# A change to a kernel

A Trainium2 kernel in raw Bass. Each change is traced through the code before it is run; then its result is given, and at the end why.

## The inputs

From the reference program:

~~~python
D_MODEL = 1024
BATCH = 1
SEQ = 512
DEPTH = 2
CHUNK = 64
N_A_LAYERS = DEPTH // 2
N_B_LAYERS = DEPTH - N_A_LAYERS
RWKV_HEAD = 64
RWKV_HEADS = D_MODEL // RWKV_HEAD
DECAY_LORA = 64
A_LORA = 64
GATE_LORA = 160
LNX_EPS = 64e-5
DA_HEAD_DIM = 64
DA_HEADS = D_MODEL // (2 * DA_HEAD_DIM)
DA_V_DIM = 2 * DA_HEAD_DIM
ROPE_DIM = DA_HEAD_DIM // 4
ROPE_THETA = 500000.0
Q_BLOCK = 128
SUBLN_EPS = 1e-5
D_FF = ((8 * D_MODEL + 3 * 256 - 1) // (3 * 256)) * 256
NORM_EPS = 1e-6
MIX_WIDTH = D_MODEL
BRANCH = MIX_WIDTH // 2
GLA_HEADS = 4
GLA_DK = BRANCH // 2 // GLA_HEADS
GLA_DV = BRANCH // GLA_HEADS
GLA_RANK = 16
GLA_TAU = 16.0
GLA_CHUNK = 64
SGU_GROUPS = 4
SGU_CHUNK = 128
SGU_CH = BRANCH // SGU_GROUPS
RET_HEADS = 4
RET_DK = BRANCH // 2 // RET_HEADS
RET_DV = BRANCH // RET_HEADS
RET_CHUNK = 128
ROPE_BASE = 10000.0
POOL_WINDOWS = (2, 4, 8, 16)
POOL_CH = BRANCH // len(POOL_WINDOWS)
DN_ALPHA = (2 * DEPTH) ** 0.25
DN_BETA = (8 * DEPTH) ** -0.25
LN_EPS = 1e-5
def setup_inputs(seed=0):
    out = dict(first_inputs(seed))
    for name, value in second_inputs(seed + 1).items():
        if name != "x":
            out[name + "_2"] = value
    return out
def setup_inputs(seed=0):
    import zlib
    import numpy as np
    out = dict(_drawn_inputs(seed))
    spreads = {}
    factors = {'rw_w1': 3.249,
     'rw_w2': 3.244,
     'rw_lnx_w': 3.751,
     'kv_g': 3.315,
     'k_norm_g': 5.156,
     'da_q_norm_g': 4.976,
     'da_lam_q2': 3.169,
     'da_subln_g': 5.336,
     'l0_b_a_2': 8.0,
     'l0_gla_norm_g_2': 3.67,
     'l0_sgu_ln_g_2': 8.0,
     'l0_sgu_ln_b_2': 31.238,
     'l0_b_s_2': 3.28,
     'l1_ret_norm_g_2': 3.806,
     'l1_pool_scale_2': 8.0,
     'l1_ln_b_2': 2.806}
    for name, (base, spread) in spreads.items():
        noise = np.random.default_rng([zlib.crc32(name.encode()), seed]).standard_normal(out[name].shape)
        drawn = base * np.exp(spread * noise) if base else spread * noise
        out[name] = __import__('jax').numpy.asarray(drawn.astype(out[name].dtype))
    for name, factor in factors.items():
        out[name] = (out[name] * factor).astype(out[name].dtype)
    return out
~~~

## The kernel

This version passes the check below. Parts that the changes do not touch are left out, as marked.

~~~python
from contextlib import ExitStack
import numpy as np
import concourse.bass as bass
from concourse import mybir
F32 = mybir.dt.float32
F32R = mybir.dt.float32r
BF16 = mybir.dt.bfloat16
I32 = mybir.dt.int32
ALU = mybir.AluOpType
ACT = mybir.ActivationFunctionType
AX = mybir.AxisListType
P = 128
S = 512
D = 1024
KT = D // P
TT = S // P
F = 2816
FT = F // P
HEADS, HN = 16, 64
# ... lines 20 to 23 left out
EXPW = float(np.exp(-0.5))
# ... lines 25 to 36 left out
NCST = C_ORDER + 16
# ... lines 38 to 148 left out
def make_plan():
# ... lines 150 to 171 left out
    for n, c in (("oq", 1), ("ok", 1), ("ov", 2), ("op", 2), ("ogd", 2), ("ogc", 2)):
# ... lines 173 to 207 left out
        self.before = {}
        self.user = {}
    def add(self, key, banks, eng):
        banks = (banks,) if isinstance(banks, int) else tuple(banks)
        self.n[eng] += 1
        self.info[key] = (banks, eng, len(self.order), self.n[eng])
        self.before[key] = [self.user[b] for b in banks if b in self.user]
        for b in banks:
            self.user[b] = ("job", key)
        self.order.append(key)
# ... lines 218 to 275 left out
ODD_BESIDE = ("op", "ogd", "ogc")
ODD_AT = {0: (("rt", 0),), 1: (("rt", 1),), 3: (("rt", 2),), 4: (("rt", 3),), 8: (("ks", 0),),
# ... lines 278 to 302 left out
TAIL = ([("X", NCH - 2)] + units_of_out(0, 1) + [("U", NCH - 2), ("center", 2)] + units_of_out(1, 3)
        + [("W", 1), ("SY", NCH - 2), ("spread", 2), ("scale", 2), ("bv", 3), ("YS", NCH - 2), ("yt", 2, 0)]
        + units_of_out(3, 5) + [("X", NCH - 1), ("yt", 2, 1)] + units_of_out(5, 6) + [("U", NCH - 1)]
        + units_of_out(6, 8) + [("Oe", 0), ("W", 2), ("SY", NCH - 1), ("YS", NCH - 1), ("vb", 3)])
END = (units_of_out(8, 16) + [("center", 3), ("spread", 3), ("yh", 2), ("W", 3), ("scale", 3), ("Oe", 1)]
       + units_of_out(16, 18) + [("yt", 3), ("yh", 3)] + units_of_out(18, 24))
def core_slots(tt):
# ... lines 310 to 324 left out
    for name in ("start", "X0", "N0", "center", "U0", "T0", "SY0", "N1", "spread", "YS0", "scale", "T1", "bv", "bt", "yt",
                 "N2", "X1", "T2", "U1", "N3", "SY1", "T3", "YS1", "vb", "N4", "Ak", "T4", "Rb", "T5", "bonT", "AV", "Rk",
                 "kt"):
        if not tt and name in BONUS_AFTER:
# ... lines 329 to 335 left out
        elif name in ("center", "spread", "scale", "yt") and tt >= 2:
# ... lines 337 to 345 left out
        if not tt and name in gates:
            out += [("G", gates[name])]
    return out
def make_jobs():
# ... lines 350 to 366 left out
    for tt in range(TT + 2):
# ... lines 368 to 475 left out
    j.step("oq")
    j.step("ok")
    for k in range(KT):
        j.add(("xT", 1, k), 4 + k % 2, "D")
    for n in ("ov", "op", "ogd", "ogc"):
        j.step(n)
    for n in range(48):
        for what, i in ODD_AT.get(n, ()):
# ... lines 484 to 486 left out
            elif what == "rt":
# ... lines 488 to 492 left out
            elif what in ("rmean", "rrb"):
                j.add((what, i), 6 + i % 2, "D")
            elif what == "sq" and i == 3:
                j.add(("rvar",), 4, "A")
    j.step("oo")
    for i in range(4):
        j.add(("gb", i), 4 + i, "D")
    return j
NDMA = {"g1": 1, "elr": 1}
def raw_count(n):
    return sum(NDMA.get(PL.slots[q][0], 2) for q in range(n % 2, n + 1, 2))
def regions(n, t):
    name = PL.slots[n][0]
    v = t[:, :].rearrange("p (k c) -> p k c", k=8)
# ... lines 507 to 519 left out
def build(nc, t, out):
    JB = make_jobs()
    ctx = ExitStack()
    with ctx:
# ... lines 524 to 538 left out
        def sem(name):
            return ctx.enter_context(nc.semaphore(name))
        x = sb("x", [P, KT, S])
        xf = sb("xf", [P, 2, S])
        rt = sb("rt", [P, S])
        cst = sb("cst", [P, NCST])
# ... lines 545 to 550 left out
        yshift, ymean, rstd = sb("yshift", [P, TT]), sb("ymean", [P, TT]), sb("rstd", [P, TT])
        ybias, ypart = sb("ybias", [P, TT]), sb("ypart", [P, TT])
# ... lines 553 to 571 left out
        a_ = here(arena + size([P, KT, S + 1], F32))
        prow = [a_("prow0", [P, P]), a_("prow1", [NROWS_B, P])]
        heads_f = a_("heads_f", [P, D])
        a_ = here(arena)
# ... lines 576 to 600 left out
        mixk = [rt, here(midf_at + size([P, len(CORE_MASKS), CH], F32))("mixk", [P, S])]
# ... lines 602 to 630 left out
        a_ = here(arena)
# ... lines 632 to 634 left out
        a_ = here(arena)
# ... lines 636 to 649 left out
        a_ = here(arena)
# ... lines 651 to 675 left out
        a_ = here(arena)
        omix = a_("omix", [P, KT, S])
        oqk = a_("oqk", [P, 4, S])
        ov = a_("ov", [P, TT, S])
        ogc = a_("ogc", [P, 4, S])
        ogd = a_("ogd", [P, 4, S])
# ... lines 682 to 688 left out
        pool16 = a_("pool16", [P, 16])
        wpl = a_("wpl", [P, 4, P])
        on_hi = a_("on_hi", [P, S], F32R)
        on_lo = a_("on_lo", [P, S], F32R)
        assert a_.spot[0] <= (end - 5 * size([P, S], F32)) // 32 * 32, (a_.spot[0] - end) / 2048
# ... lines 694 to 699 stand in the diff
        x_in = [sem(f"x_in{i}") for i in range(4)]
        heads_in = sem("heads_in")
        keep_in = sem("keep_in")
        lvl_in = sem("lvl_in")
        raw_full = [sem("raw_full0"), sem("raw_full1")]
# ... lines 705 to 708 left out
        job_done = sem("job_done")
# ... lines 710 to 752 left out
        pad_p = sem("pad_p")
        sv_ready = sem("sv_ready")
        gate_p = sem("gate_p")
        mix_a = sem("mix_a")
# ... lines 757 to 762 stand in the diff
        rot_done = sem("rot_done")
        r_state = sem("r_state")
        win_p, win_d = sem("win_p"), sem("win_d")
        omix_a = sem("omix_a")
        def bank(i, n=S):
            return psum[:, i, 0:n]
        def job_banks(key):
            return tuple(b % 8 for b in JB.info[key][0])
        def wait_done(eng, key):
            eng.wait_ge(job_done, JB.info[key][2] + 1)
# ... lines 773 to 788 left out
        def pcol(name, i=0, rows=slice(0, P)):
            return pv[rows, PV[name] + i:PV[name] + i + 1]
        def c_(name, n=P, o=0):
            return cst[:, CST[name] + o:CST[name] + o + n]
# ... lines 793 to 835 left out
        def token_rows(tt, k0=0, k1=KT):
            return x[:, k0:k1, P * tt:P * tt + P]
# ... lines 838 to 846 left out
        def _(sp):
            def weight_src(n):
# ... lines 849 to 852 left out
                inner = {"eq": ("l0_w_in_2", 0), "ek": ("l0_w_in_2", 256), "ev": ("l0_w_in_2", 512),
                         "ega": ("l0_w_in_2", 1024), "eu": ("l0_w_in_2", 1552), "esv": ("l0_w_in_2", 2064),
                         "egb": ("l0_w_in_2", 2576), "oq": ("l1_w_in_2", 0), "ok": ("l1_w_in_2", 256),
                         "ov": ("l1_w_in_2", 512), "ogc": ("l1_w_in_2", 1024), "op": ("l1_w_in_2", 1536),
                         "ogd": ("l1_w_in_2", 2048)}
# ... lines 858 to 875 left out
            def fill(n):
                if n >= 2:
                    sp.wait_ge(lo_ready, n - 1)
                for dst, src in weight_src(n):
                    sp.dma_start(dst, src).then_inc(raw_full[n % 2], 16)
# ... lines 881 to 883 left out
            def fill_ffn(layer):
                n0 = PL.first_slot[f"gu{layer}"]
                src = t["ffn_w_gu"][layer].rearrange("(k p) (g c) -> p k g c", p=P, g=2)
                with sp.Fori(0, FT // 2) as i:
                    for j in range(2):
                        sp.wait_ge(lo_ready, n0 + j - 1 + 2 * i)
                        d3 = wv(weight_raw[(n0 + j) % 2])
                        for g in range(2):
                            sp.dma_start(d3[:, :, P * g:P * g + P],
# ... lines 893 to 896 left out
                with sp.Fori(0, 2) as i:
                    for j in range(6):
                        sp.wait_ge(lo_ready, n0 + j - 1 + 6 * i)
                        ks = 8 if j % 3 < 2 else 6
                        for k0, k1 in ((0, 4), (4, ks)):
                            sp.dma_start(wv(weight_raw[(n0 + j) % 2])[:, k0:k1, :],
# ... lines 903 to 905 left out
            def fill_rows(i, rows):
                r = 0
                for name, n in rows:
                    src = t[name]
                    if name in ("k_norm_g", "da_q_norm_g"):
                        src = src if len(src.shape) == 1 else src[0]
                        for half in range(2):
                            sp.dma_start(prow[i][r:r + 1, 64 * half:64 * half + 64],
                                         src.rearrange("(a b) -> a b", a=1)).then_inc(rows_in[i], 16)
                    else:
                        dims = " ".join("abc"[:len(src.shape)])
                        flat = src.rearrange(f"{dims} -> ({dims})") if len(src.shape) > 1 else src
                        sp.dma_start(prow[i][r:r + n, :], flat.rearrange("(r c) -> r c", c=P)).then_inc(rows_in[i], 16)
                    r += n
            sp.dma_start(c_("ident"), t["c_main"][:, CST["ident"]:CST["ident"] + P]).then_inc(ident_in, 16)
            for i in range(4):
                sp.dma_start(xtok[:, :, 256 * i:256 * i + 256],
# ... lines 923 to 926 left out
            for i, name in enumerate(("da_lam_q1", "da_lam_k1", "da_lam_q2", "da_lam_k2")):
                sp.dma_start(lamr[0:1, 64 * i:64 * i + 64], t[name]).then_inc(lam_in, 16)
            fill(1)
            for i, name in enumerate(("rw_w1", "rw_a1")):
                sp.dma_start(first_raw[:, :, 64 * i:64 * i + 64], t[name][0].rearrange("(k p) c -> p k c", p=P)
                             ).then_inc(lora_in[0], 16)
            sp.dma_start(cst[:, P:NCST], t["c_main"][:, P:NCST]).then_inc(cst_in, 16)
            fill_rows(1, ROWS_B)
            sp.dma_start(heads_f[:, :], t["c_heads"]).then_inc(heads_in, 16)
            sp.dma_start(keep[:, :], t["c_keep"]).then_inc(keep_in, 16)
            wait_done(sp, ("xh", KT - 1))
            for i, name in enumerate(("rw_w2", "rw_a2")):
                sp.dma_start(second_raw[halves(i), :], t[name][0]).then_inc(lora_in[1], 16)
# ... lines 940 to 943 left out
            sp.wait_ge(mid_l, 2)
            sp.dma_start(lvl[:, :, :], t["c_levels"].rearrange("p (n c) -> p n c", c=CH)).then_inc(lvl_in, 16)
            fill_product("g2")
            wait_job(sp, ("T", TT - 1, 0, 1))
            fill(OUT_SLOT)
            wait_job(sp, ("AV", TT - 1))
# ... lines 950 to 953 left out
            wait_product(sp, "dn0")
            sp.dma_start(rope[:, :, :], t["c_rope"].rearrange("p (a s) -> p a s", a=2)).then_inc(rope_in, 16)
# ... lines 956 to 960 left out
            wait_product(sp, "dn1")
            sp.dma_start(keep_e[:, :], t["c_keep"]).then_inc(small_in, 16)
            sp.dma_start(wa2[:, :], t["l0_w_a2_2"]).then_inc(small_in, 16)
            sp.dma_start(ws[:, :, :], t["l0_w_s_2"].rearrange("g t s -> t g s")).then_inc(small_in, 16)
            sp.dma_start(bsr[0:1, :], t["l0_b_s_2"].rearrange("(a g) t -> a (g t)", a=1)).then_inc(small_in, 16)
            for name in ("elr", "ev", "esv", "eu", "egb", "ega", "eo"):
                fill_product(name)
            fill_product("oq")
            fill_product("ok")
            wait_product(sp, "eo")
            sp.dma_start(posi[:, :], t["positions_2"].to_broadcast([P, S])).then_inc(pos_in, 16)
            sp.dma_start(cret[:, :], t["c_ret"]).then_inc(odd_in, 16)
            sp.dma_start(wpl[:, :, :], t["l1_w_pool_2"].rearrange("g c d -> c g d")).then_inc(odd_in, 16)
            for name in ("ov", "op", "ogd", "ogc", "oo"):
                fill_product(name)
            wait_job(sp, ("rrb", 3))
            for i, name in enumerate(("l1_ln_g_2", "l1_ln_b_2")):
                src = t[name]
                dims = " ".join("abc"[:len(src.shape)])
# ... lines 980 to 986 stand in the diff
        @block.gpsimd
        def _(pool):
            seq = [0]
            def link(ins):
                seq[0] += 1
                ins.then_inc(pool_seq, 1)
                pool.wait_ge(pool_seq, seq[0])
# ... lines 994 to 1004 left out
            def low_product(name):
                for i in range(sum(1 for q in PL.slots if q[0] == name)):
                    low(PL.first_slot[name] + i)
# ... lines 1008 to 1026 left out
            for name in ("r", "g1", "v", "g2"):
                low_product(name)
# ... lines 1029 to 1053 left out
            for name in ("q", "kk", "kv", "ao"):
                low_product(name)
            low_ffn(1)
            low(PL.first_slot["eq"], cut=False)
            for name in ("ek", "elr", "ev", "esv", "eu", "egb", "ega"):
                low_product(name)
            wait_product(pool, "egb")
# ... lines 1061 to 1069 stand in the diff
            link(pool.memset(psh[:, :, 0:PAD], 0.0))
            wait_product(pool, "op")
            for g in range(4):
                if g >= 1:
                    pool.wait_ge(win_d, g)
# ... lines 1075 to 1079 left out
                                             src[:, PAD - sh:PAD - sh + S], ALU.add)
                    if i < g:
                        link(ins)
                    src = dst
                ins.then_inc(win_p, 1)
# ... lines 1085 to 1090 stand in the diff
            def link(ins):
                seq[0] += 1
                ins.then_inc(act_seq, 1)
                act.wait_ge(act_seq, seq[0])
            def ffn(layer):
# ... lines 1096 to 1139 left out
            def mix_first(v, mu, k):
                i = 8 * v + k
                if v == 0:
                    if k % 2 == 0:
                        empty(("xh", k), h_sb[:, k, 1:S + 1], scale=pcol("g_mix", k))
# ... lines 1145 to 1149 left out
                act.activation(mixed_at(k), h_sb[:, k, 1:S + 1], ACT.Copy,
                               scale=omu[:, 8 * mu + k:8 * mu + k + 1]).then_inc(mix_half, 1)
# ... lines 1152 to 1160 left out
            def norm_squares(i, v=None, early=None):
# ... lines 1162 to 1172 left out
                act.activation(rt[:, :], bank(6), ACT.Sqrt, bias=cst[:, C_EPS6:C_EPS6 + 1],
                               scale=1.0 / D).then_inc(job_a, 1)
# ... lines 1175 to 1193 left out
            def layer_norm(n):
# ... lines 1195 to 1199 left out
                for p in range(2):
                    k0, k1 = ((0, 6), (6, 8))[p]
                    for tt in range(TT):
                        if p == 0 and tt:
                            act.wait_ge(ln_sq, 2 * TT * n + tt)
                        elif p:
                            act.wait_ge(ln_sq, 2 * TT * n + TT)
                            act.wait_ge(ln_x, TT * n + tt + 1)
# ... lines 1208 to 1215 stand in the diff
                        act.activation(token_rows(tt), token_rows(tt), ACT.Identity, bias=ybias[:, tt:tt + 1],
                                       scale=rstd[:, tt:tt + 1]).then_inc(ln_za, 1)
                    for k in range(KT):
                        empty(("xF", k), x[:, k, :], ACT.Identity, bias=pcol("l0_ln_b_2", k),
                              scale=pcol("l0_ln_g_2", k))
                        wait_job(act, ("xF", k))
                        x_high1(XV["odd"], k, x)
                        if k == 5:
                            next_slot(PL.first["oq"])
            def odd_angles():
                act.wait_ge(ang_d, 1)
                act.activation(csn[:, 1, :], orw[:, 0, :], ACT.Sin)
                act.activation(csn[:, 0, :], orw[:, 0, :], ACT.Sin, scale=0.5).then_inc(ang_a, 1)
            act.wait_ge(ident_in, 16)
            act.activation(ybias[:, :], cst[:, 0:TT], ACT.Sqrt)
# ... lines 1231 to 1233 left out
            act.activation(ypart[:, :], ypart[:, :], ACT.Sqrt).then_inc(tok_root, 1)
# ... lines 1235 to 1243 left out
            def ring_first(j):
# ... lines 1245 to 1249 left out
                act.activation(mixed_at(j), h_sb[:, j % KT, 1:S + 1], ACT.Copy,
                               scale=omu[:, mu:mu + 1]).then_inc(ring_half, 1)
# ... lines 1252 to 1258 left out
            def low_rank(n, func):
                rows, key = halves(n), ("first", n)
                wait_done(act, key)
                act.activation(midf[rows, :], psum[rows, job_banks(key)[0], :], func).then_inc(job_a, 1)
                wait_job(act, key)
                act.activation(mid_hi[rows, :], midf[rows, :], ACT.Copy).then_inc(mid_h, 1)
            def sigmoids(slot):
                for m in SECOND_AT.get(slot, ()):
                    key, k = ("second", m), m % KT
                    wait_done(act, key)
                    act.activation((u0, af)[m // KT][:, k, :], bank(job_banks(key)[0]), ACT.Sigmoid,
                                   bias=pcol(("rw_w0", "rw_a0")[m // KT], k)).then_inc(job_a, 1)
# ... lines 1271 to 1276 left out
            def key_tile(k):
                act.activation(sgf[:, k % 2, :], kf[:, k, :], ACT.Square, scale=pcol("rw_k_k", k)).then_inc(sq_k, 1)
                act.wait_ge(w_sum, k + 1)
                act.activation(u0[:, k, :].rearrange("p (n c) -> p n c", c=CH)[:, :, 1:CH],
                               rf[:, k, :].rearrange("p (n c) -> p n c", c=CH)[:, :, 0:CH - 1], ACT.Exp,
                               scale=-EXPW).then_inc(w_exp, 1)
                if k >= 2:
                    act.wait_ge(key_d, 5 * (k - 2) + 5)
                act.activation(mixk[k % 2][:, :], af[:, k, :], ACT.Identity, bias=oka[:, k:k + 1],
                               scale=pcol("rw_k_a", k)).then_inc(k_gain, 1)
                act.activation(pchunk[:, k, :], rf[:, k, CH - 1:S:CH], ACT.Exp, scale=-EXPW)
                act.activation(grow[k % 2][:, :], rf[:, k, :], ACT.Exp, scale=EXPW).then_inc(k_grow, 1)
                act.wait_ge(k_grow, k + 1)
                act.activation(rf[:, k, :], rf[:, k, :], ACT.Exp, scale=-EXPW).then_inc(r_decay, 1)
# ... lines 1291 to 1312 left out
            for j in range(9, 16):
                ring_high(j)
                if j == 10:
                    low_rank(0, ACT.Tanh)
                    act.activation(ybias[:, :], cst[:, 0:TT], ACT.Sigmoid)
# ... lines 1318 to 1332 left out
            act.activation(sgf[:, 0, :], bank(4), ACT.Sqrt).then_inc(job_a, 1)
# ... lines 1334 to 1358 left out
            for h in range(2):
                at_ = CST["ident"] + CH * h
                ins = act.activation(TN0[halves(h), :, :, 0, :, :].rearrange("p g b k c -> p (g b) k c"),
                                     cst[halves(h), None, None, at_:at_ + CH].to_broadcast([CH, 4, 4, CH]), ACT.Copy)
            ins.then_inc(eye_ready, 1)
            for tt in range(TT + 2):
                for what, n, *lv in core_slots(tt):
                    if what == "B" and n == KT:
                        wait_done(act, ("bonus",))
                        act.activation(rt[0:16, :], psum[0:16, 5, :], ACT.Copy).then_inc(job_a, 1)
# ... lines 1369 to 1418 left out
                    elif what == "vb":
# ... lines 1420 to 1422 left out
                        for k in range(KT):
                            last = act.activation(rf[:, k, P * n:P * n + P],
                                                  psum[:, b + k // 4, P * (k % 4):P * (k % 4) + P], ACT.Identity,
                                                  bias=pcol("rw_lnx_b", k))
# ... lines 1427 to 1431 left out
                    elif what == "spread":
                        act.wait_ge(y_var, n + 1)
                        act.activation(per_head(1), per_head(1), ACT.Sqrt, bias=cst[:, C_EPSL:C_EPSL + 1],
                                       scale=1.0 / HN).then_inc(y_root, 1)
                    elif what == "W":
                        high(OUT_SLOT + n)
                    elif what == "yh":
                        for half in range(2 if n == TT - 1 else 1):
                            k = slice(4 * half, 4 * half + 4) if n == TT - 1 else slice(0, KT)
                            act.wait_ge(z_ready, n + half + 1)
# ... lines 1442 to 1452 left out
            def qk_part(n):
                for what, w, i in QK_AT.get(n, ()):
# ... lines 1455 to 1459 left out
                    elif what == "root":
# ... lines 1461 to 1466 left out
                        act.activation(rq if w == "q" else rk, bank(job_banks(key)[0]), ACT.Sqrt,
                                       bias=cst[:, C_EPS6:C_EPS6 + 1], scale=1.0 / HN).then_inc(job_a, 1)
# ... lines 1469 to 1480 left out
            def values_out(i, m):
                for r in range(2):
                    tt = 2 * m + r
                    ins = act.activation(av[:, tt, 256 * i:256 * i + 256],
                                         psum[:, step_banks(PL.first["kv"] + i)[m], 256 * r:256 * r + 256],
                                         ACT.Copy, scale=col[:, 24 + tt:25 + tt])
# ... lines 1487 to 1490 left out
            for p in range(N_UNITS + 2):
# ... lines 1492 to 1500 left out
                if p < N_UNITS:
# ... lines 1502 to 1504 left out
                    for sub in range(2):
                        q = 2 * (p % 3) + sub
                        ins = act.activation(Pb[:, q, 0:P * (tq + 1)], psum[:, b[sub], 0:P * (tq + 1)], ACT.Exp,
                                             bias=col[:, 4 + q:5 + q],
                                             scale=invq[:, tq, 2 * hd + sub:2 * hd + sub + 1],
# ... lines 1510 to 1523 left out
                if p == N_UNITS:
                    act.activation(ybias[:, :], cst[:, 0:TT], ACT.Sqrt)
            wait_done(act, ("osq",))
            act.activation(rt[:, :], bank(job_banks(("osq",))[0]), ACT.Sqrt, scale=1.0 / P
                           ).then_inc(job_a, 1)
            act.wait_ge(kn_f, 6)
            act.activation(n_hi[:, :], rt[:, :], ACT.Copy).then_inc(kn_h, 1)
# ... lines 1531 to 1550 left out
            for m in range(2):
                wait_done(act, ("za", m))
                ins = act.activation(gw[:, m, :], bank(job_banks(("za", m))[0]), ACT.Abs, bias=pcol("l0_b_a_2", m))
            link(ins)
            link(act.activation(gw[:, 0:2, :], gw[:, 0:2, :], ACT.Exp, scale=-1.0))
            act.activation(gw[:, 0:2, :], gw[:, 0:2, :], ACT.Ln, bias=cst[:, CST["ones"]:CST["ones"] + 1]
# ... lines 1557 to 1559 left out
            act.activation(gend[:, :, :], gcum[:, :, CH - 1:S:CH], ACT.Exp, scale=1.0 / 16)
            act.activation(gw[:, 0:2, :], gcum[:, :, :], ACT.Exp, scale=1.0 / 16)
            act.activation(gw[:, 2:4, :], gcum[:, :, :], ACT.Exp, scale=-1.0 / 16).then_inc(gl_a, 1)
            plain_last("esv", esv, func=ACT.Gelu_apprx_tanh)
            def even_part(n):
                for what, i in EVEN_AT.get(n, ()):
# ... lines 1566 to 1586 left out
                    elif what == "root":
                        for key, dst in (("gosq", rt[:, :]), ("svar", elr[:, :])):
                            wait_done(act, (key,))
                            act.activation(dst, bank(job_banks((key,))[0]), ACT.Sqrt,
                                           bias=cst[:, C_EPS5:C_EPS5 + 1], scale=1.0 / P).then_inc(job_a, 1)
                    elif what == "inv":
# ... lines 1593 to 1595 left out
                        act.activation(en_hi[:, :], (rt[:, :], elr[:, :])[i], ACT.Copy).then_inc(kn_h, 1)
# ... lines 1597 to 1613 left out
            plain_last("oq", oqk, ahead=False)
            plain_last("ok", oqk[:, 2:4, :])
            plain_last("ov", ov, tokens=True)
            def odd_part(n):
                for what, i in ODD_AT.get(n, ()):
# ... lines 1619 to 1628 left out
                    elif what == "inv":
                        wait_done(act, ("rvar",))
                        act.activation(rt[:, :], bank(job_banks(("rvar",))[0]), ACT.Sqrt,
                                       bias=cst[:, C_EPS5:C_EPS5 + 1], scale=1.0 / P).then_inc(job_a, 1)
                        act.wait_ge(kn_f, 9)
                        act.activation(on_hi[:, :], rt[:, :], ACT.Copy).then_inc(kn_h, 1)
# ... lines 1635 to 1637 left out
            for p_, (name, dst, func) in enumerate((("op", opp[:, :, PAD:PAD + S], ACT.Copy),
                                                    ("ogd", ogd, ACT.Silu), ("ogc", ogc, ACT.Silu))):
# ... lines 1640 to 1645 left out
        def _(dve):
            seq = [0]
            def link(ins):
                seq[0] += 1
                ins.then_inc(dve_seq, 1)
                dve.wait_ge(dve_seq, seq[0])
# ... lines 1652 to 1666 left out
            def norm_scale(i):
                wait_job(dve, ("rms", i))
                dve.reciprocal(rt[:, :], rt[:, :]).then_inc(rt_ready, 1)
# ... lines 1670 to 1684 left out
            def out_add(s):
                cols, t0 = OUT_AT[s]
                dve.wait_ge(kstep, step_end(s))
                for m in range(2):
                    rows = x[:, 2 * cols + m, t0:t0 + 256]
                    last = dve.tensor_tensor(rows, rows, psum[:, step_banks(s)[m], 0:256], ALU.add)
# ... lines 1691 to 1704 left out
            def ffn(layer):
                s0 = PL.first[f"gu{layer}"]
                with dve.Fori(0, FT // 2) as i:
                    for j in range(2):
                        b = step_banks(s0 + j)
                        dve.wait_ge(kstep, step_end(s0 + j) + 16 * i)
                        dve.tensor_tensor(sgate[:, j, :], rt[:, :], bank(b[0]), ALU.mult).then_inc(ff_raw, 1)
                        dve.tensor_tensor(xf[:, j, :], rt[:, :], bank(b[1]), ALU.mult).then_inc(step_d, 1)
# ... lines 1713 to 1720 left out
            def new_state(old, new, key):
                b = bank(job_banks(key)[0]).rearrange("p (h c) -> p h c", h=4)
                for half in range(2):
                    own = c_("blk")[:, 64 * half:64 * half + 1]
                    if old is not None:
                        ins = dve.scalar_tensor_tensor(out=new[:, half:4:2, :], in0=b[:, half:4:2, :], scalar=own,
                                                       in1=old[:, half:4:2, :], op0=ALU.mult, op1=ALU.add)
                    else:
                        ins = dve.tensor_scalar(new[:, half:4:2, :], b[:, half:4:2, :], own, None, ALU.mult)
# ... lines 1730 to 1735 left out
            def layer_norm(n):
                name = ("eo", "oo")[n]
                wait_job(dve, ("xT", n, KT - 1))
                for i in range(4):
# ... lines 1740 to 1742 left out
                    for tt in range(TT):
# ... lines 1744 to 1747 left out
                        rows = token_rows(tt, 2 * i, 2 * i + 2)
                        ins = dve.scalar_tensor_tensor(
                            out=rows, in0=rows, scalar=ALPHA,
# ... lines 1751 to 1764 left out
                link(dve.tensor_reduce(ymean[:, :], ysum[:, :, :], AX.X, ALU.add))
                link(dve.tensor_scalar(ymean[:, :], ymean[:, :], -1.0 / D, None, ALU.mult))
                dve.wait_ge(ln_shift, n + 1)
                link(dve.tensor_tensor(ybias[:, :], ymean[:, :], yshift[:, :], ALU.subtract))
                link(dve.tensor_tensor(ybias[:, :], ybias[:, :], ybias[:, :], ALU.mult))
                dve.wait_ge(ln_sq, 2 * TT * (n + 1))
                link(dve.tensor_reduce(ypart[:, :], ysq[:, :, :], AX.X, ALU.add))
                dve.scalar_tensor_tensor(out=ypart[:, :], in0=ypart[:, :], scalar=1.0 / D, in1=ybias[:, :], op0=ALU.mult,
                                         op1=ALU.subtract).then_inc(ln_var, 1)
                def product_with_gain(tt, half):
                    rows = token_rows(tt, 4 * half, 4 * half + 4)
                    dve.scalar_tensor_tensor(out=rows, in0=rows, scalar=ymean[:, tt:tt + 1],
                                             in1=bank(job_banks(("gb", half))[0]).rearrange("p (k c) -> p k c", c=P),
                                             op0=ALU.add, op1=ALU.mult).then_inc(ln_t, 1)
                if n:
                    for half in range(2):
                        wait_done(dve, ("gb", half))
# ... lines 1782 to 1796 stand in the diff
                    for half in range(2):
                        dve.wait_ge(ln_t, 2 * tt + half + 1)
                        if tt == 0:
                            wait_done(dve, ("gb", 2 + half))
                        dve.scalar_tensor_tensor(
                            out=ost[:, tt, S * half:S * half + S].rearrange("p (k c) -> p k c", c=P),
                            in0=token_rows(tt, 4 * half, 4 * half + 4), scalar=rstd[:, tt:tt + 1],
                            in1=bank(job_banks(("gb", 2 + half))[0]).rearrange("p (k c) -> p k c", c=P),
                            op0=ALU.mult, op1=ALU.add).then_inc(ln_out, 1)
            def head_inverse(key, count, hi, lo):
                wait_job(dve, key)
                dve.reciprocal(rt[:, :], rt[:, :]).then_inc(kn_f, 1)
                dve.wait_ge(kn_h, count)
                dve.tensor_tensor(lo[:, :], rt[:, :], hi[:, :].bitcast(F32), ALU.subtract).then_inc(kn_l, 1)
# ... lines 1811 to 1822 left out
            dve.reciprocal(rstd[:, :], ypart[:, :]).then_inc(tok_inv, 1)
            dve.wait_ge(tok_inv, 1)
            for tt in range(TT):
                ins = dve.tensor_scalar(dg[:, tt, :], c_("ident"), rstd[:, tt:tt + 1], None, ALU.mult)
# ... lines 1827 to 1848 left out
            def mid_low(n, rows):
                dve.wait_ge(mid_h, n)
                dve.tensor_tensor(mid_lo[rows, :], midf[rows, :], mid_hi[rows, :].bitcast(F32),
# ... lines 1852 to 1943 left out
            for tt in range(TT + 2):
                for what, n, *lv in core_slots(tt):
# ... lines 1946 to 2023 left out
                    elif what == "scale":
# ... lines 2025 to 2029 left out
                    elif what == "yt":
# ... lines 2031 to 2042 left out
                        def gated(k):
                            rows = tile_of(rf, n)[:, k, :]
                            dve.tensor_tensor(rows, rows, tile_of(gate, n)[:, k, :], ALU.mult).then_inc(z_ready, 1)
# ... lines 2046 to 2062 left out
                    elif what == "yh" and n == TT - 1:
                        for half in range(2):
                            k = slice(4 * half, 4 * half + 4)
                            dve.wait_ge(yh_ready, n + half + 1)
# ... lines 2067 to 2082 left out
            def scaled(name, dst, steps):
                for i in steps:
                    s = PL.first[name] + i
                    dve.wait_ge(kstep, step_end(s))
                    for m in range(2):
                        ins = dve.tensor_tensor(dst[:, 2 * i + m, :], rt[:, :], bank(step_banks(s)[m]), ALU.mult)
# ... lines 2089 to 2291 left out
            wait_product(dve, "ok")
            dve.wait_ge(odd_in, 32)
            dve.memset(est[0][:, :, :], 0.0).then_inc(r_state, 1)
            def odd_part(n):
                for what, i in ODD_AT.get(n, ()):
# ... lines 2297 to 2350 left out
                    elif what == "pool":
                        wait_product(dve, "ogd")
                        dve.scalar_tensor_tensor(out=omix[:, 4 + i, :], in0=ps, scalar=pcol("l1_pool_scale_2", i),
                                                 in1=ogd[:, i, :], op0=ALU.mult, op1=ALU.mult).then_inc(job_d, 1)
# ... lines 2355 to 2374 left out
        def _(pe):
            order = [0]
            def begin(key):
                assert JB.order[order[0]] == key, (JB.order[order[0]], key)
                order[0] += 1
                wait_banks(pe, key)
                return job_banks(key)[0]
# ... lines 2382 to 2512 left out
            def low_rank(i):
                def part(k):
# ... lines 2515 to 2528 left out
                    for m in SECOND_AT.get(slot, ()):
                        n, c = m // KT, slice(P * (m % KT), P * (m % KT) + P)
                        rows = halves(n)
# ... lines 2532 to 2537 left out
            for i in range(4):
                if i == 1:
# ... lines 2540 to 2542 left out
                    pe.transpose(psum[:, b, 0:NROWS_B], prow[1][:, :],
                                 cst[0:NROWS_B, CST["ident"]:CST["ident"] + NROWS_B]).then_inc(job_done, 1)
# ... lines 2545 to 2578 left out
            for tt in range(TT + 2):
                for what, n, *lv in core_slots(tt):
# ... lines 2581 to 2598 left out
                    elif what in ("N", "T"):
# ... lines 2600 to 2608 left out
                        def rows(q, r):
# ... lines 2610 to 2652 left out
                    elif what == "bonT":
                        wait_job(pe, ("bonus",))
                        b = begin(("bonT", 0))
                        for i in range(TT):
                            ins = pe.transpose(psum[:, b, 16 * i:16 * i + 16], rt[0:16, P * i:P * i + P],
# ... lines 2658 to 2759 left out
            pe.matmul(psum[:, b, 0:2], cst[0:1, CST["ones"]:CST["ones"] + P], col[0:1, 14:16], start=True,
                      stop=True).then_inc(job_done, 1)
            def qk_part(n):
                for what, w, i in QK_AT.get(n, ()):
# ... lines 2764 to 2779 left out
                    elif what == "tq":
                        wait_job(pe, ("hsq", "q", 0))
                        b = begin(("tq",))
                        for tt in range(TT):
                            ins = pe.matmul(psum[:, b, 16 * tt:16 * tt + 16], xf[:, 1, P * tt:P * tt + P],
                                            cst[:, C_ORDER:C_ORDER + 16], start=True, stop=True,
# ... lines 2786 to 2798 left out
            for tt in range(TT):
                ins = pe.matmul(psum[:, b, tt:tt + 1], rt[0:1, P * tt:P * tt + P],
                                cst[0:1, CST["ones"]:CST["ones"] + 1], start=True, stop=True)
# ... lines 2802 to 2827 left out
            def scores(i):
# ... lines 2829 to 2832 left out
                for sub in range(2):
                    rows = slice(64 * sub, 64 * sub + 64)
                    ins = pe.matmul(psum[:, b + sub, 0:P * (tq + 1)], aq[rows, hd, P * tq:P * tq + P],
                                    ak[rows, hd, 0:P * (tq + 1)], start=True, stop=True)
# ... lines 2837 to 2921 left out
            def keys_and_scores(name, tt, qk):
# ... lines 2923 to 2928 left out
                for half in range(2):
                    rows = slice(64 * half, 64 * half + 64)
                    for m in range(2):
                        ins = pe.matmul(psum[:, b + half, P * m:P * m + P], qk[rows, 2 + m, tk], qk[rows, m, tk],
                                        start=True, stop=True)
                ins.then_inc(job_done, 1)
            def state_update(key, tt, rows, v):
                b = begin(key)
                for h in range(4):
                    ins = pe.matmul(psum[:, b, P * h:P * h + P], kt2[rows, tt % 2, P * (h // 2):P * (h // 2) + P],
                                    v[rows, tt, P * h:P * h + P], start=True, stop=True)
# ... lines 2940 to 2951 left out
            def even_part(n):
                for what, i in EVEN_AT.get(n, ()):
# ... lines 2954 to 2993 left out
                    elif what == "sg":
# ... lines 2995 to 2997 left out
                        for tt in range(TT):
                            o = psum[:, b, P * tt:P * tt + P]
                            pe.matmul(o, svt[:, i % 2, P * tt:P * tt + P], wsT[:, i, :], start=True, stop=False)
                            ins = pe.matmul(o, cst[0:1, CST["ones"]:CST["ones"] + P], bsr[0:1, P * i:P * i + P],
# ... lines 3002 to 3008 left out
            pe.wait_ge(ln_za, 2)
# ... lines 3010 to 3014 left out
            product("oq", XV["odd"])
            features(PL.first["ok"], parts=lambda k: to_tokens(1, k))
            product("ov", None, tokens)
            pe.wait_ge(odd_in, 32)
            def odd_part(n):
                for what, i in ODD_AT.get(n, ()):
                    if what == "rt":
                        wait_product(pe, "ok")
                        b = begin(("rt", i))
# ... lines 3024 to 3027 left out
                    elif what == "ru":
                        wait_job(pe, ("rkt", i))
                        state_update(("ru", i), i, slice(0, P), ov)
                    elif what == "ro":
                        wait_job(pe, ("rs", i))
                        pe.wait_ge(r_state, i + 1)
                        outputs(("ro", i), i, slice(0, P), est[i % 2], oqi, ov)
# ... lines 3035 to 3056 left out
                        pe.wait_ge(kn_l, 9)
                        b = begin(("rrb", i))
                        two(bank(b), heads_r[:, P * i:P * i + P], (on_hi[:, :], on_lo[:, :])).then_inc(job_done, 1)
            for i in range(6):
                name = ODD_BESIDE[i // 2]
                features(PL.first[name] + i % 2, parts=lambda k: odd_part(8 * i + k), tiles=MIX_ORDER if i == 5 else None)
            product("oo", XV["oddmix"], tokens)
            pe.wait_ge(rows_last, 32)
            for i in range(4):
                b = begin(("gb", i))
                pe.matmul(bank(b), cst[0:1, CST["ones"]:CST["ones"] + P], last_rows[0:1, S * i:S * i + S], start=True,
                          stop=True).then_inc(job_done, 1)
_INS = ["x", "g_mix", "g_ffn", "rw_mu", "rw_w_r", "rw_w_k",
        "rw_w_v", "rw_w_o", "rw_w0", "rw_w1", "rw_w2", "rw_a0",
        "rw_a1", "rw_a2", "rw_g1", "rw_g2", "rw_k_k", "rw_k_a",
        "rw_r_k", "rw_lnx_w", "rw_lnx_b", "kv_g", "kv_w", "k_norm_g",
        "da_w_q", "da_q_norm_g", "da_lam_q1", "da_lam_k1", "da_lam_q2", "da_lam_k2",
        "da_subln_g", "da_w_o", "ffn_w_gu", "ffn_w_down", "positions_2", "l0_w_in_2",
# ... lines 3075 to 3094 left out
~~~

## The check

Each version is built for the chip and then run in the instruction-level simulator with its race detector on. The run must end, and the outputs must be finite and agree with the reference within bounds. A version can fail by a data race, a semaphore race, a deadlock, NaN or inf, wrong values, a read of memory that it has not written, or a refusal by the build. The simulator fills memory that was never written with NaN and refuses most reads of bytes that still belong to an earlier tile.

## Change 1, to the kernel above

~~~diff
--- before.py
+++ after.py
@@ -694,6 +694,7 @@
         a_ = here(arena)
         ost = a_("ost", [P, TT, D])
         last_rows = a_("last_rows", [1, 2 * D])
+        gbs = a_("gbs", [P, 4, S])
         psum = ctx.enter_context(nc.psum_tensor("psum", [P, 8, S], F32))
         ident_in, cst_in = sem("ident_in"), sem("cst_in")
         rows_in = [sem("rows_in0"), sem("rows_in1")]
@@ -757,6 +758,7 @@
         ln_x, ln_shift, ln_sq, ln_var = sem("ln_x"), sem("ln_shift"), sem("ln_sq"), sem("ln_var")
         ln_root, ln_scale, ln_zd, ln_za = sem("ln_root"), sem("ln_scale"), sem("ln_zd"), sem("ln_za")
         ln_half = sem("ln_half")
+        gb_sb, ln_last = sem("gb_sb"), sem("ln_last")
         ln_t, ln_out, rows_last = sem("ln_t"), sem("ln_out"), sem("rows_last")
         odd_in, pos_in = sem("odd_in"), sem("pos_in")
         ang_d, ang_a = sem("ang_d"), sem("ang_a")
@@ -980,7 +982,10 @@
                 flat = src.rearrange(f"{dims} -> ({dims})") if len(src.shape) > 1 else src
                 sp.dma_start(last_rows[0:1, D * i:D * i + D], flat.rearrange("(r c) -> r c", r=1)).then_inc(rows_last, 16)
             for tt in range(TT):
-                sp.wait_ge(ln_out, 2 * tt + 2)
+                if tt < TT - 1:
+                    sp.wait_ge(ln_out, 2 * tt + 2)
+                else:
+                    sp.wait_ge(ln_last, 2)
                 sp.dma_start(out.rearrange("a (t p) d -> p (a t) d", p=P)[:, tt, :], ost[:, tt, :]
                              ).then_inc(out_sem, 16)
             sp.wait_ge(out_sem, 16 * TT)
@@ -1061,9 +1066,10 @@
             for g in range(4):
                 pool.tensor_tensor(mix[:, 4 + g, :], mix[:, 4 + g, :], egb[:, g, :], ALU.mult).then_inc(gate_p, 1)
             low_product("eo")
+            low_product("oq")
             wait_product(pool, "eo")
             pool.memset(opp[:, :, 0:PAD], 0.0).then_inc(pad_p, 1)
-            for name in ("oq", "ok", "ov", "op", "ogd"):
+            for name in ("ok", "ov", "op", "ogd"):
                 low_product(name)
             pool.wait_ge(pad_p, 1)
             pool.wait_ge(rot_done, 4)
@@ -1085,6 +1091,17 @@
                 if g in (1, 3):
                     low(PL.first_slot["ogc"] + g // 2)
             low_product("oo")
+            pool.wait_ge(ln_za, TT - 1)
+            pool.wait_ge(gb_sb, 2)
+            for half in range(2):
+                rows = token_rows(TT - 1, 4 * half, 4 * half + 4)
+                ins = pool.tensor_tensor(rows, rows, gbs[:, half, :].rearrange("p (k c) -> p k c", c=P), ALU.mult)
+            link(ins)
+            pool.wait_ge(gb_sb, 4)
+            for half in range(2):
+                pool.tensor_tensor(ost[:, TT - 1, S * half:S * half + S].rearrange("p (k c) -> p k c", c=P),
+                                   token_rows(TT - 1, 4 * half, 4 * half + 4),
+                                   gbs[:, 2 + half, :].rearrange("p (k c) -> p k c", c=P), ALU.add).then_inc(ln_last, 1)
         @block.scalar
         def _(act):
             seq = [0]
@@ -1208,8 +1225,18 @@
                         act.activation(junk[:, 2 * tt:2 * tt + 2, :] if p else junk[:, k0:k1, :],
                                        token_rows(tt, k0, k1), ACT.Square, bias=yshift[:, tt:tt + 1],
                                        accum_out=ysq[:, tt, p:p + 1]).then_inc(ln_sq, 1)
+                    if p == 0:
+                        act.activation(rt[:, 0:TT], cst[:, 0:TT], ACT.Sqrt)
                 act.wait_ge(ln_var, n + 1)
                 act.activation(ypart[:, :], ypart[:, :], ACT.Sqrt, bias=cst[:, C_EPS5:C_EPS5 + 1]).then_inc(ln_root, 1)
+                if n:
+                    for i in range(4):
+                        if i == 2:
+                            act.wait_ge(ln_scale, 2)
+                            act.activation(token_rows(TT - 1), token_rows(TT - 1), ACT.Identity,
+                                           bias=ybias[:, TT - 1:TT], scale=rstd[:, TT - 1:TT]).then_inc(ln_za, 1)
+                        wait_done(act, ("gb", i))
+                        act.activation(gbs[:, i, :], bank(job_banks(("gb", i))[0]), ACT.Copy).then_inc(gb_sb, 1)
                 if n == 0:
                     act.wait_ge(ln_scale, 1)
                     for tt in range(2, TT):
@@ -1782,15 +1809,15 @@
                         product_with_gain(0, half)
                 dve.wait_ge(ln_root, n + 1)
                 link(dve.reciprocal(rstd[:, :], ypart[:, :]))
+                dve.tensor_tensor(ybias[:, :], ymean[:, :], rstd[:, :], ALU.mult).then_inc(ln_scale, 1)
                 if n == 0:
-                    dve.tensor_tensor(ybias[:, :], ymean[:, :], rstd[:, :], ALU.mult).then_inc(ln_scale, 1)
                     for tt in range(2):
                         dve.tensor_scalar(token_rows(tt), token_rows(tt), ymean[:, tt:tt + 1], rstd[:, tt:tt + 1],
                                           ALU.add, ALU.mult).then_inc(ln_zd, 1)
                     for k in range(KT):
                         x_low1(XV["odd"], k, x)
                     return
-                for tt in range(TT):
+                for tt in range(TT - 1):
                     for half in range(2):
                         if tt:
                             product_with_gain(tt, half)
~~~

### Trace

1. Hunks in order.
- `gbs` [P,4,S] F32, 8 KiB, placed after `ost` (16 KiB) and `last_rows` (8 KiB) at `arena`.
- New semaphores `gb_sb`, `ln_last`.
- SP: the out DMA of tt=3 waits `ln_last` 2; tt 0..2 keep `ln_out` 2, 4, 6.
- Pool: `low_product("oq")` moves ahead of `wait_product(pool, "eo")` and the `opp` pad memset.
- Pool tail: two multiplies on x tile 3, a link, and two adds into `ost[:, 3]`.
- ACT: a Sqrt into `rt[:, 0:4]` after pass p=0. For n=1, four copies of the "gb" banks into `gbs`, with one Identity on tile 3 between them.
- DVE: the `ybias`/`ln_scale` line is hoisted for both n; the n=1 tile loop runs 0..2.

2. Space and overlay. `gbs` covers arena bytes 24 to 32 KiB. The odd layout puts `omix` at 0 to 16, `oqk` at 16 to 24 and `ov` at 24 to 32 KiB, with more buffers above, so there is no growth past the arena. Could `ov` still be read? The printed readers of `ov` are PE's "ru" and "ro" matmuls. ACT writes `gbs` only after `wait_done(act, ("gb", i))`, and the "gb" jobs come after product "oo" in PE order. The Trainium skill's TensorE page has matmuls completing in program order, so those reads are finished. That overlay is safe.

3. `ost[:, 3]` covers 12 to 16 KiB, which is `omix` tiles 6 and 7. Pool writes there after `ln_za` 3, behind `ln_scale` 2, which follows the DVE statistics of the finished "oo" output. The splits that fed "oo" are upstream of that, so nothing stale remains.

4. Counts. `ln_za`: n=0 gives tt=2, 3, value 2; n=1 adds one, value 3. Pool waits `TT - 1` = 3. `ln_scale`: 1 after n=0, 2 after n=1; ACT waits 1 and then 2. `gb_sb`: copies 0 and 1 give 2, copies 2 and 3 give 4; Pool waits 2 then 4. `ln_last`: two adds, value 2. `ln_out`: six increments, SP's last wait is 6. `ln_t` for tt=2 reaches 6, matching `2 * tt + half + 1`. All are reachable, and none is met early.

5. Arithmetic for tile 3. `ymean` holds minus the mean (`-1.0 / D`), so `ybias` = -mean·rstd and the Identity gives (x-mean)·rstd. `gbs[:, 0:2]` is the gain and `gbs[:, 2:4]` the bias, because `last_rows` holds gain at 0..D and bias at D..2D. Views are [P,4,128] on both sides. The result is the same function as on DVE.

6. Is tile 3 of x free when ACT overwrites it? DVE waits `ln_sq` 16 before `ln_var`, so the squares have completed. DVE's own writes precede `ln_scale`. DVE no longer touches tile 3. Pool waits `ln_za` 3.

7. `ybias` in n=1: its previous reader is the `ypart` instruction that raises `ln_var`. DVE then waits `ln_root` 2, which ACT raises after `ln_var`. The linked `reciprocal` makes `rstd` complete before the multiply. Ordered.

8. Pool pair: `link(ins)` waits only on the second multiply. Each Q7 core runs its instructions in sequence on its own 16 partitions, and the second completion needs all eight cores; both halves have the same partitions. The first multiply is therefore done before the adds. Every Pool operand is SBUF, and F32 tensor_tensor is legal there.

9. Pool reorder: can `low_product("oq")` block "eo"? SP fills "oq" before its own "eo" wait. The low parts of "oq" may wait for ACT's high parts of "oq". No printed line on the way to that point waits on `pad_p`, and `opp` is first filled by product "op", much later. The body of `low` is left out; no cycle is visible.

10. `rt[:, 0:4]`: the input is identity entries 0 or 1, so the Sqrt is finite. DVE's printed reads of `rt` in `head_inverse` precede the products whose rows ACT is squaring. Temporaries in left-out lines cannot be checked.

11. PSUM banks of "gb". Each job is registered as `j.add(("gb", i), 4 + i, "D")`, with DVE as its one evacuator. Now ACT reads them as well: `act.activation(gbs[:, i, :], bank(...), ACT.Copy)`. What separates the two engines? For bank 4, DVE raises `ln_var` 2, then waits only `wait_done(dve, ("gb", 0))` and runs `product_with_gain(0, 0)`. ACT waits `ln_var` 2, runs a Sqrt on [P,4], waits for the same job and copies bank 4. `ln_root` orders later DVE work after ACT's Sqrt; it does not order ACT's copy after DVE's gain product. No semaphore runs from `ln_t` to ACT.

12. By durations, if the bank is already filled, DVE's 512-column read from PSUM starts right after `ln_var` and takes about (120+512)/0.96 = 660 ns. ACT's small Sqrt takes roughly 0.2 µs, after which its copy of bank 4 starts inside that window. If filling is late, both are released by the same `job_done` value and start together. Bank 5 follows the same pattern.

13. Banks 6 and 7: ACT copies them after its Identity on tile 3. DVE's output steps for tt=0, 1, 2 read banks 6 and 7, and `product_with_gain` for tt=1, 2 rereads 4 and 5. No wait separates those either.

14. Are two reads harmless? The Trainium skill's PSUM page counts ScalarE reading against VectorE reading in one bank and quadrant as `PSUM_COLLISION`, with wrong data in the readers, and both accesses span all four quadrants. A plain race rule would need a write, and none exists here, so the finding depends on the detector treating bank sharing by two readers as a conflict. The printed code consistently gives each job one evacuating engine.

15. Weighing: counts, arithmetic, overlays and the Pool chain hold. The one real defect is unordered ACT and DVE reads of banks 4 to 7, met first on bank 4 just after `ln_var` 2. The forecast is a PSUM bank conflict there; the remaining doubt is whether a read against a read is flagged, since otherwise the values are right.

Verdict before the run: it fails with a data race (chance of passing: 42 in 100).

### Result

The version failed with a data race.

~~~text
PsumBankConflict: PSUM bank conflict (core 0): Activation READ(psum) and the earlier DVE READ(psum) both use PSUM bank 4, partitions 0-31, and nothing orders them: the earlier instruction is DVE instruction #1250 and engine Activation is only synchronized with DVE instructions through #1249.
Prior Instruction I-5690 : DVE TensorScalarPtr wait:S[job_done]>=412 out=[dt.float32@x_49_set:[[4096, 128], [512, 4], [1, 128]]] in=[dt.float32@x_49_set:[[4096, 128], [512, 4], [1, 128]], dt.float32@ymean_61_set:[[4, 128], [1, 1]], dt.float32@psum_set+2048:[[4096, 128], [1, 512]]] op0=AluOpType.add reverse0=False op1=AluOpType.mult reverse1=False apply_transpose=False is_tensor_scalar_addr=False is_scalar_tensor_tensor=True is_tensor_tensor_scan=False negate_second_output=False  update:S[ln_t]++1
Current Instruction I-3384 : ACT Activation wait:S[job_done]>=412 out=[dt.float32@gbs_186_set:[[2048, 128], [1, 512]]] in=[dt.float32@psum_set+2048:[[4096, 128], [1, 512]], 0, 1, 0] func=ActivationFunctionType.Copy  update:S[gb_sb]++1
~~~

## Trying a fix

Step 11 found this fault: DVE I-5690 is `product_with_gain(0, 0)`, ACT I-3384 the copy into `gbs[:, 0, :]`; both wait `job_done` 412 and read bank 4 unordered. Steps 12 and 13 extend it to banks 5 to 7. DVE should read `gbs` behind `gb_sb`.

~~~diff
--- before.py
+++ after.py
@@ -1802,9 +1802,9 @@
                     rows = token_rows(tt, 4 * half, 4 * half + 4)
                     dve.scalar_tensor_tensor(out=rows, in0=rows, scalar=ymean[:, tt:tt + 1],
-                                             in1=bank(job_banks(("gb", half))[0]).rearrange("p (k c) -> p k c", c=P),
+                                             in1=gbs[:, half, :].rearrange("p (k c) -> p k c", c=P),
                                              op0=ALU.add, op1=ALU.mult).then_inc(ln_t, 1)
                 if n:
                     for half in range(2):
-                        wait_done(dve, ("gb", half))
+                        dve.wait_ge(gb_sb, half + 1)
                         product_with_gain(0, half)
                 dve.wait_ge(ln_root, n + 1)
@@ -1825,9 +1825,9 @@
                         dve.wait_ge(ln_t, 2 * tt + half + 1)
                         if tt == 0:
-                            wait_done(dve, ("gb", 2 + half))
+                            dve.wait_ge(gb_sb, 3 + half)
                         dve.scalar_tensor_tensor(
                             out=ost[:, tt, S * half:S * half + S].rearrange("p (k c) -> p k c", c=P),
                             in0=token_rows(tt, 4 * half, 4 * half + 4), scalar=rstd[:, tt:tt + 1],
-                            in1=bank(job_banks(("gb", 2 + half))[0]).rearrange("p (k c) -> p k c", c=P),
+                            in1=gbs[:, 2 + half, :].rearrange("p (k c) -> p k c", c=P),
                             op0=ALU.mult, op1=ALU.add).then_inc(ln_out, 1)
             def head_inverse(key, count, hi, lo):
~~~

ACT becomes the only reader of the four "gb" banks; DVE and Pool share `gbs`, which is never rewritten. DVE waits `gb_sb` 1 to 4. Copies 0 and 1 need nothing from DVE after `ln_var`, and `ln_scale` 2 follows them before copies 2 and 3, so no cycle forms. No space is added. The remaining risk is a fault in the Pool tail, which the stopped run did not clear. Chance of passing: 86 in 100.

The patched version passed the check.

The run confirms that the patch cures the fault in the simulator; the patched version was not run on a chip. DVE's products now read the rows from `gbs`, and tile 3 stays with ACT and Pool. Each of DVE's products on tile 0 now waits for ACT's copy of the rows that it reads. `j.add(("gb", i), 4 + i, "D")` still names DVE although only ACT now reads those banks.

## Why change 1 failed

The rule comes from the check and the Trainium skill's PSUM page: ACT and DVE must be ordered when they use one bank and quadrant, even if both only read. Before the change, DVE alone read the "gb" rows, so its queue sufficed.

A chip would be harmed where the reads overlap: that page measured the collision on 20 of 20 executes, with readers mostly getting wrong data. This kernel on a chip: not run.

The trace in hindsight. The forecast before the first run was right. Step 11 decided it and holds: no semaphore runs from `ln_t` to ACT. The failing run settles step 14's open doubt: two reads of one bank are flagged. That run reported only bank 4; the same gap for banks 5, 6 and 7 in steps 12 and 13 follows from the code. The patched version has none of them, as only ACT reads those rows from PSUM. Its pass also supports, in the simulator, the counts, overlays and Pool chain of steps 2 to 8. Step 9 rested on the left-out body of `low`, and step 10 on left-out users of `rt`; the pass shows no fault at either.

To carry over. When work is split so that a second engine also reads a PSUM result, check that semaphore waits, direct or through another engine, order the two engines' accesses to each bank and quadrant, even if both only read. Waiting on the same producing matmul does not order them.
